# A change to a kernel

A Trainium2 kernel in raw Bass. Each change is traced through the code before it is run; then its result is given, and at the end why.

## The inputs

From the reference program:

~~~python
D_MODEL = 1024
BATCH = 1
SEQ = 256
DEPTH = 2
MEM_TOKENS = 256
HEAD_DIM = 64
ROPE_THETA = 500000.0
PARTIAL_ROT = HEAD_DIM // 4
Q_BLOCK = 128
RMS_EPS = 1e-6
LN_EPS = 1e-5
DSA_HEADS = 8
DSA_TOPK = 256
IDX_HEADS = 4
IDX_DIM = 64
MLA_HEADS = 8
MLA_Q_RANK = 384
MLA_KV_RANK = 256
MLA_NOPE = 64
MLA_ROPE = 32
MLA_V = 64
DIFF_HEADS = 4
DIFF_DIM = 64
SGU_CHUNK = 128
SGU_GROUPS = 8
SGU_WIDTH = 512
MEM_HEADS = 4
MEM_DIM = 128
N_BRANCH = 5
BRANCH_WIDTH = 512
SPLIT_SIZES = (
    DSA_HEADS * HEAD_DIM, HEAD_DIM, HEAD_DIM,
    IDX_HEADS * IDX_DIM, IDX_DIM, IDX_HEADS,
    MLA_Q_RANK, MLA_KV_RANK, MLA_ROPE,
    2 * DIFF_HEADS * DIFF_DIM, 2 * DIFF_HEADS * DIFF_DIM, DIFF_HEADS * 2 * DIFF_DIM,
    SGU_WIDTH, SGU_WIDTH,
    MEM_HEADS * MEM_DIM,
    N_BRANCH * BRANCH_WIDTH,
    N_BRANCH * D_MODEL,
)
IN_WIDTH = sum(SPLIT_SIZES)
DEPTH_2 = 1
D_MIX = D_MODEL
GLA_HEADS = 4
GLA_DV = (D_MIX // 2) // GLA_HEADS
GLA_DK = GLA_DV // 2
GLA_GATE_RANK = 16
def setup_inputs(seed=0):
    out = dict(first_inputs(seed))
    for name, value in second_inputs(seed + 1).items():
        if name != "x":
            out[name + "_2"] = value
    return out
def setup_inputs(seed=0):
    import zlib
    import numpy as np
    out = dict(_drawn_inputs(seed))
    spreads = {}
    factors = {'mla_q_norm_g': 8.0,
     'mla_kv_norm_g': 3.812,
     'diff_norm_g': 6.499,
     'sgu_ln_g': 7.255,
     'sgu_ln_b': 7.552,
     'sgu_b': 5.286,
     'mem_norm_g': 8.0,
     'b_gla_gate_2': 3.174,
     'g_gla_out_2': 3.339}
    for name, (base, spread) in spreads.items():
        noise = np.random.default_rng([zlib.crc32(name.encode()), seed]).standard_normal(out[name].shape)
        drawn = base * np.exp(spread * noise) if base else spread * noise
        out[name] = __import__('jax').numpy.asarray(drawn.astype(out[name].dtype))
    for name, factor in factors.items():
        out[name] = (out[name] * factor).astype(out[name].dtype)
    return out
~~~

## The kernel

This version passes the check below. Parts that the changes do not touch are left out, as marked.

~~~python
from contextlib import ExitStack
import numpy as np
import concourse.bass as bass
from concourse import mybir
F32 = mybir.dt.float32
F32R = mybir.dt.float32r
BF16 = mybir.dt.bfloat16
I32 = mybir.dt.int32
ALU = mybir.AluOpType
ACT = mybir.ActivationFunctionType
AX_X = mybir.AxisListType.X
P = 128
TILES = 2
TOK = P * TILES
BANK = 512
RAW_SLOTS = 4
# ... lines 17 to 23 left out
COL = dict(zip(NAMES, np.concatenate([[0], np.cumsum(WIDTHS)[:-1]]).tolist()))
# ... lines 25 to 35 left out
ADA_PARTS = 12
# ... lines 37 to 40 left out
        self.eng, self.sem, self.n = eng, sem, 0
    def did(self, ins):
        self.n += 1
        return ins.then_inc(self.sem, 1)
    def settle(self):
        if self.n:
            self.eng.wait_ge(self.sem, self.n)
# ... lines 48 to 59 left out
def unit(name, lhs, kc, src, n, pair=None, opens=True, closes=True):
    x = Record()
    x.name, x.lhs, x.kc, x.src, x.n, x.pair, x.opens, x.closes = name, lhs, kc, src, n, pair, opens, closes
    return x
def step(name, kind, after=(), before=None, narrow=False, j=0, kc=0, src=None, dst=None, gain=None, gain_ready=None, shift=None,
         scale=1.0, w=P, rows=P, b="", t=0, g=0, r=0, i=0, n=0, heads=()):
    s = Record()
    s.name, s.kind, s.after, s.before, s.narrow, s.j, s.kc, s.src, s.dst = name, kind, after, before, narrow, j, kc, src, dst
    s.gain, s.gain_ready, s.shift, s.scale, s.w, s.rows, s.b, s.t, s.g = gain, gain_ready, shift, scale, w, rows, b, t, g
# ... lines 69 to 79 stand in the diff
                x.pair, pairs = pairs % 2, pairs + 1
            x.turn = closed.get(x.pair, 0)
# ... lines 82 to 90 left out
            placed[x.name] = len(self.slabs)
        for s in steps:
# ... lines 93 to 99 stand in the diff
            assert n <= end, (s.name, lo, end)
            placed[s.name] = n
# ... lines 102 to 108 left out
        self.bank, self.seq, count, uses = {}, {}, {}, [0] * AUX
        narrow = 0
        for kind, s in self.order:
# ... lines 112 to 124 left out
        self.unit = {x.name: x for x in units}
# ... lines 126 to 162 left out
def take_bank(m, pe, k):
    if k.turn:
        pe.wait_ge(m.aux_done[k.bank], k.turn)
def aux_is_done(m, plan, name):
    k = plan.bank[name]
    return m.aux_done[k.bank], k.turn + 1
# ... lines 169 to 171 left out
def turn_blocks(m, pe, k, blocks, ready):
    take_bank(m, pe, k)
    for r in ready:
        pe.wait_ge(*r)
    for i, src in enumerate(blocks):
        last = pe.transpose(m.aux[0:src.shape[-1], k.bank, i * P:(i + 1) * P], src, m.ident[:, :])
    last.then_inc(m.aux_ready, 1)
# ... lines 179 to 188 left out
        last = act.activation(hi[:, k0:k0 + kn, :], m.aux[:, k.bank, 0:kn * TOK].rearrange("p (k n) -> p k n", n=TOK), ACT.Copy)
# ... lines 190 to 201 left out
        last = dve.tensor_tensor(lo[:, k0:k0 + kn, :], m.aux[:, k.bank, 0:kn * TOK].rearrange("p (k n) -> p k n", n=TOK),
                                 hi[:, k0:k0 + kn, :].bitcast(F32), ALU.subtract)
# ... lines 204 to 209 left out
def mean_square(dve, st, stats, out, src, width):
# ... lines 211 to 219 left out
    mean = stats[:, :, 2, 0]
# ... lines 221 to 227 stand in the diff
    plan = Plan([], steps)
    with nc.Block() as block:
        @block.sync
        def _(sp):
            sp.dma_start(m.mixed[:, :, :], mem[0].rearrange("(t p) d -> p t d", p=P)).then_inc(m.mem_in, 16)
            sp.dma_start(m.h[:, :, :], x[0].rearrange("(t p) d -> p t d", p=P)).then_inc(m.small_in, 16)
# ... lines 234 to 255 stand in the diff
            st.did(pool.memset(m.ident[:, :], 0.0))
# ... lines 257 to 274 left out
        def _(dve):
# ... lines 276 to 286 left out
            dve.memset(m.rel_bias[REL_BUCKETS:REL_BUCKETS + 1, :], 1.0).then_inc(m.ones_ready, 1)
# ... lines 288 to 294 stand in the diff
            dve.wait_ge(m.freqs, len(FREQ))
# ... lines 296 to 302 left out
            for out, quarter in ((m.sin_in, 0.0), (m.cos_in, 0.25)):
# ... lines 304 to 309 left out
                src = a
                for part in TWO_PI_PARTS:
                    st.did(dve.scalar_tensor_tensor(out[:, :, :], k, -part, src, ALU.mult, ALU.add))
                    st.settle()
                    src = out[:, :, :]
# ... lines 315 to 317 left out
                for op, turn in ((ALU.is_gt, -1.0), (ALU.is_lt, 1.0)):
                    st.did(dve.tensor_scalar(k, out[:, :, :], -turn * PI_BELOW, turn * float(np.float32(2 * np.pi)), op, ALU.mult))
                    st.settle()
# ... lines 321 to 331 stand in the diff
            act.activation(m.c_tanh, m.c_col, ACT.Tanh, scale=0.5).then_inc(m.gate_tanh, 1)
# ... lines 333 to 335 left out
            act.wait_ge(m.angles, 2)
# ... lines 337 to 343 left out
            act.activation(m.bias_out, m.aux[0:MOBA_HEADS, 0, 0:REL], ACT.Copy).then_inc(m.bias_rows_ready, 1)
        @block.tensor
        def _(pe):
            pe.wait_ge(m.consts, 1)
            for _, s in plan.order:
                turn_blocks(m, pe, plan.bank[s.name], split_blocks(s, m), [(m.normed, 1)])
            pe.wait_ge(*aux_is_done(m, plan, "mem0"))
# ... lines 351 to 366 stand in the diff
    def inw(name, col, n):
        return unit(name, "x", 8, part(w_in[l], col, n), n)
    us = [unit("memk", "mem", 8, part(mem_w_kv[l], 0, 512), 512), unit("memv", "mem", 8, part(mem_w_kv[l], 512, 512), 512)]
    us += [inw("u_" + n, COL[n], 512) for n in ("sv", "su", "eq", "dq", "dk", "dv")]
    us += [inw("u_p0", 0, 512), inw("u_p1", 512, 512), inw("u_p2", 1024, 512), inw("u_p3", 1536, 100)]
    def branch(b):
        n = BRANCHES[b]
        out = [inw("gate_" + b, COL["gates"] + 512 * n, 512)]
        for j in range(2):
            out += [inw(f"merge_{b}{j}", COL["merge"] + 1024 * n + 512 * j, 512),
# ... lines 377 to 384 stand in the diff
    return us
# ... lines 386 to 403 left out
def layer_steps(m):
    def region(name, n=512):
        return lambda t: m.proj[:, t, COL[name]:COL[name] + n]
    def split(name, kc, src, dst, after, before, gain=None, gain_ready=None):
        return [step(f"{name}{j}", "split", after=after, before=before, j=j, kc=kc, src=src, dst=dst, gain=gain,
                     gain_ready=gain_ready) for j in range(-(-kc // 2))]
    def turn(name, n, src, w, dst, rows, after, scale=1.0):
# ... lines 411 to 432 left out
    s += turn("iq", 2, region("iq", 256), P, m.iq, P, [("u_p1", 3), ("v_e10", 0)])
    s += [step(f"dots{2 * t + i}", "dots", after=[("iq0", 1)], t=t, heads=[i, i + 2]) for t in range(TILES) for i in range(2)]
# ... lines 435 to 441 stand in the diff
    s += turn("bk", 8, lambda t: m.kfull[:, t, :], 96, m.k["b"], 96, [("ukv1", 3), ("diff_mix", 0)])
# ... lines 443 to 450 stand in the diff
        steps = [s for k, s in plan.order if k == "score"]
# ... lines 452 to 473 left out
        last = act.activation(m.pexp[:, n % PEXP, i * w:(i + 1) * w], m.aux[:, k.bank, i * w:(i + 1) * w], ACT.Exp,
                              bias=m.neg_max[:, 4 * n + i:4 * n + i + 1], accum_out=m.sums[s.b][:, s.t, h:h + 1])
    last.then_inc(m.aux_done[k.bank], 1)
def keep_probs(m, act, plan, s):
# ... lines 478 to 481 left out
    act.activation(m.pt[:, hs, 0:c, :], m.aux[:, k.bank, :].rearrange("p (h c n) -> p h c n", c=c, n=P),
                   ACT.Copy).then_inc(m.aux_done[k.bank], 1)
def inverse_sums(m, dve, st, plan, att, s):
    n = len(s.heads)
    inv = m.inv[:, s.t, 0:n]
    for hs in groups(s.b, s.t):
        dve.wait_ge(*aux_is_done(m, plan, att.score_of[s.b, s.t, hs[0]].name))
    st.settle()
# ... lines 490 to 496 stand in the diff
    ropes_done = {r: plan.seq[r] + 1 for r in ROPES}
# ... lines 498 to 502 left out
    OUT = {"a": "aq", "b": "cq", "c": "dq", "d": "su", "e": "eq"}
# ... lines 504 to 528 left out
            return m.vb[:, c, 64 * h:64 * h + 64]
        return m.memv[:, c, 128 * h:128 * h + 128]
# ... lines 531 to 544 stand in the diff
                    turn_blocks(m, pe, plan.bank[s.name], split_blocks(s, m), src_ready)
                elif kind == "turn":
# ... lines 547 to 610 left out
        def _(act):
# ... lines 612 to 622 left out
            for kind, s in plan.order:
# ... lines 624 to 626 left out
                elif kind == "evac":
                    src = m.pairs[s.pair][:, :, 0:s.n]
                    done = m.dense_done[s.pair]
                    if s.name[:3] in ("mem", "u_s", "u_e", "u_d", "u_p", "uq0", "uq1"):
                        act.wait_ge(m.slab_used, plan.last_slab[s.name] + 1)
                        if s.name in ("memk", "memv"):
                            dst = {"memk": m.memk, "memv": m.memv}[s.name][:, :, :]
                        elif s.name[:2] == "uq":
                            c = COL["su"] + 512 * int(s.name[2])
                            dst = m.proj[:, :, c:c + s.n]
                        else:
                            c = 512 * int(s.name[3]) if s.name[:3] == "u_p" else COL[s.name[2:]]
                            dst = m.proj[:, :, c:c + s.n]
# ... lines 640 to 661 left out
                elif kind == "turn":
                    k = plan.bank[s.name]
                    act.wait_ge(m.aux_ready, k.n + 1)
                    if s.name[:2] == "bk":
                        act.wait_ge(m.diffed, TILES)
                    act.activation(s.dst[:, 2 * s.j:2 * s.j + 2, :],
                                   m.aux[0:s.rows, k.bank, :].rearrange("p (k n) -> p k n", n=TOK), ACT.Copy,
                                   scale=s.scale).then_inc(m.aux_done[k.bank], 1)
                elif kind == "score":
# ... lines 671 to 676 stand in the diff
            for sem_, n in ((m.small_in, 16), (m.sgu_in, 16), (m.small_in2, 32), (m.small_in3, 48), (m.small_in4, 32)):
                act.wait_ge(sem_, n)
        @block.gpsimd
        def _(pool):
            st = Steps(pool, m.pool_step)
            def rotate(x, heads, half, cos, sin, last_inc):
# ... lines 683 to 692 left out
                ins = pool.tensor_tensor(x, x, r, ALU.add)
                if last_inc is None:
                    st.did(ins)
                else:
                    ins.then_inc(last_inc, 1)
# ... lines 698 to 703 stand in the diff
                    pool.wait_ge(m.sgu_out, TILES)
                    pool.wait_ge(*unit_is_done(m, plan, "u_dq"))
# ... lines 706 to 731 left out
        def _(dve):
# ... lines 733 to 735 left out
            def weigh(s):
# ... lines 737 to 740 left out
                for i, h in enumerate(s.heads):
                    out = sc if h == 0 else m.index_work[:, s.t, 0:w]
                    st.settle()
                    ins = dve.tensor_scalar(out, m.aux[:, k.bank, i * w:(i + 1) * w], 0.0, m.wi[:, s.t, h:h + 1], ALU.max, ALU.mult)
# ... lines 745 to 752 left out
            def choose(t):
# ... lines 754 to 757 left out
                src = sc
                for i in range(TOPK // 8):
# ... lines 760 to 763 left out
                    src = work
# ... lines 765 to 769 left out
            for kind, s in plan.order:
# ... lines 771 to 838 left out
                elif kind == "value":
# ... lines 840 to 843 left out
                    if s.b != "c":
                        dst = m.proj[:, s.t, COL[OUT[s.b]]:COL[OUT[s.b]] + 512].rearrange("p (h d) -> p h d", d=d)
                        dve.tensor_tensor(dst, bank, inv.unsqueeze(2).to_broadcast([P, n, d]), ALU.mult)\
                           .then_inc(m.aux_done[k.bank], 1)
                    else:
                        dst = m.diff_o[:, s.t, :, :, :][:, s.g, :, :]
# ... lines 850 to 902 left out
                elif kind == "evac" and s.name[:4] == "out_":
                    i, u = outs.index(s.name), s.pair
                    src = m.pairs[u]
                    mx = m.mixed[:, :, 512 * (i % 2):512 * (i % 2) + 512]
# ... lines 907 to 928 left out
REL = 384
REL_BUCKETS, REL_MAX_DIST = 32, 128
# ... lines 931 to 942 left out
def second_units(w_in, w_out, w_ff1, w_ff2):
    def part(w, col, n, row=0):
        return lambda k0, kn: w[row + k0 * P:row + (k0 + kn) * P, col:col + n].rearrange("(k p) n -> p k n", p=P)
    us = [unit("w_" + c, "x", 8, part(w_in[0], COL_2[c], n), n)
# ... lines 947 to 960 left out
def second_steps(m):
    def split(name, kc, src, dst, after, before, scale=None, shift=None, narrow=False):
        return [step(f"{name}{j}", "shifted" if scale is not None else "split", after=after, before=before, j=j, kc=kc, src=src,
                     dst=dst, gain=scale, shift=shift, gain_ready=None, narrow=narrow) for j in range(-(-kc // 2))]
    def turn(name, n, src, dst, after, scale=1.0):
        return [step(f"{name}{j}", "turn", after=after, j=j, src=src, dst=dst, scale=scale) for j in range(n // 2)]
    def region(c):
# ... lines 968 to 973 stand in the diff
    s += [step("gla_mul", "gla_mul", after=[("gla_sum2", 0), ("gla_decay", 0), ("w_gq", 0)])]
    for n, src, dst in (("qa", m.qa, m.qa_t), ("ka", m.ka, m.ka_t), ("qb", m.qb, m.qb_t)):
# ... lines 976 to 986 left out
    for j in range(FF_PARTS):
        s += split(f"hid{j}_", 4, lambda t: m.th[:, t, :], f"hid{j % 2}", [(f"up{j}", 1 if j < FF_PARTS - 1 else 1)],
# ... lines 989 to 995 stand in the diff
    def wait_uses(eng, banks):
        for b in banks:
            eng.wait_ge(m.aux_done[b], max(k.turn for k in plan.bank.values() if k.bank == b) + 1)
# ... lines 999 to 1003 left out
        return slice(64 * r, 64 * r + 64)
# ... lines 1005 to 1013 stand in the diff
            sp.wait_ge(m.sgu_in, 16)
            for t in range(TILES):
                sp.wait_ge(m.normed, 3 + t)
                sp.dma_start(out[0, t * P:(t + 1) * P, :], m.mixed[:, t, :]).then_inc(m.mem_in, 16)
            sp.wait_ge(m.mem_in, 16 * TILES)
        @block.tensor
        def _(pe):
            pe.wait_ge(m.consts, 1)
            for kind, s in plan.order:
# ... lines 1023 to 1035 left out
                elif kind == "turn":
                    ready = {"mq": [unit_is_done(m, plan, "w_mq")], "mk": [unit_is_done(m, plan, "w_mk")]}\
# ... lines 1038 to 1043 stand in the diff
                elif kind == "gla_z":
                    take_bank(m, pe, k)
                    pe.wait_ge(*aux_is_done(m, plan, "gg"))
                    pe.wait_ge(m.small_in3, 32)
# ... lines 1048 to 1121 left out
                elif kind == "value":
                    take_bank(m, pe, k)
                    for hs in groups(s.b, s.t):
                        pe.wait_ge(*aux_is_done(m, plan, att.probs_of[s.b, s.t, hs[0]].name))
                    pe.wait_ge(*unit_is_done(m, plan, "w_mv"))
                    for i, h in enumerate(s.heads):
                        v = COL_2["mv"] + 64 * h
                        for c in range(s.t + 1):
                            last = pe.matmul(m.aux[:, k.bank, i * 64:(i + 1) * 64], m.pt[:, h, c, :], m.proj_2[:, c, v:v + 64],
                                             start=c == 0, stop=c == s.t)
# ... lines 1132 to 1148 stand in the diff
                k = plan.bank.get(s.name) if kind not in ("slab", "evac") else None
                if kind == "slab":
                    if s.i + LEAD < len(plan.slabs):
                        split_high(m, act, plan.slabs[s.i + LEAD])
                elif kind == "evac" and s.name == "w_gr":
                    act.wait_ge(m.slab_used, plan.last_slab[s.name] + 1)
                    act.activation(m.th[:, :, :], m.pairs[s.pair], ACT.Tanh, scale=0.5).then_inc(m.gate_tanh, 1)
# ... lines 1156 to 1164 left out
                elif kind == "shifted":
                    k0, kn = split_cols(s, m)
                    act.wait_ge(m.shifted, plan.seq[s.name] + 1)
                    act.activation(m.lhs[s.dst][0][:, k0:k0 + kn, :], m.shift_tmp[:, s.j % 2, :, :], ACT.Copy).then_inc(m.shifted_hi, 1)
                elif kind == "turn":
# ... lines 1170 to 1175 stand in the diff
                elif kind == "gla_z":
                    act.wait_ge(m.gla_log, 1)
                    act.activation(m.th[:, 0, :], m.th[:, 0, :], ACT.Exp).then_inc(m.gla_log, 1)
                    act.wait_ge(m.gla_log, 3)
                    act.activation(m.th[:, 0, :], m.th[:, 0, :], ACT.Ln).then_inc(m.gla_log, 1)
# ... lines 1181 to 1186 left out
                elif kind == "gla_decay":
                    act.wait_ge(m.aux_ready, k.n + 1)
                    act.activation(m.decay, m.aux[:, k.bank, 0:8], ACT.Exp).then_inc(m.aux_done[k.bank], 1)
                elif kind == "inner":
                    act.wait_ge(m.aux_ready, k.n + 1)
                    act.activation(m.inner[:, s.r, :, :], m.aux[:, k.bank, :].rearrange("p (b n) -> p b n", n=P), ACT.Copy)\
                       .then_inc(m.aux_done[k.bank], 1)
                elif kind == "score":
# ... lines 1195 to 1201 stand in the diff
            st = Steps(pool, m.pool_step)
            st.did(pool.memset(m.from_start, 1.0))
# ... lines 1204 to 1231 left out
        def _(dve):
# ... lines 1233 to 1252 left out
            for kind, s in plan.order:
                k = plan.bank.get(s.name) if kind not in ("slab", "evac") else None
                if kind == "slab":
                    if s.i + LEAD < len(plan.slabs):
                        split_low(m, dve, plan.slabs[s.i + LEAD])
# ... lines 1258 to 1264 stand in the diff
                    norm(2, into_mixed(1), None)
# ... lines 1266 to 1322 left out
                elif kind == "gla_norm":
# ... lines 1324 to 1335 left out
                    st.settle()
# ... lines 1337 to 1343 stand in the diff
                    st.settle()
                    dve.scalar_tensor_tensor(o, m.th[:, :, :], 0.5, o, ALU.mult, ALU.mult).then_inc(m.gla_normed, 1)
                elif kind == "score":
                    maxima(m, dve, plan, att, s)
                elif kind == "value":
                    inv = inverse_sums(m, dve, st, plan, att, s)
                    dve.wait_ge(m.aux_ready, k.n + 1)
                    dve.tensor_tensor(m.mixed[:, s.t, 512:1024].rearrange("p (h d) -> p h d", d=64),
                                      m.aux[:, k.bank, :].rearrange("p (h d) -> p h d", d=64),
                                      inv.unsqueeze(2).to_broadcast([P, 8, 64]), ALU.mult).then_inc(m.aux_done[k.bank], 1)
                elif kind == "evac" and (s.name[0] == "y" or (s.name[:4] == "down" and s.closes)):
# ... lines 1355 to 1361 stand in the diff
                    dve.wait_ge(*unit_is_done(m, plan, s.name))
                    st.did(dve.tensor_tensor(m.h[:, :, c:c + 512], m.h[:, :, c:c + 512], m.th[:, :, :], ALU.add))
                elif kind == "evac" and s.name[:2] == "up":
                    dve.wait_ge(m.dense_done[2], s.turn + 1)
                    dve.tensor_tensor(m.th[:, :, :], m.th[:, :, :], m.th[:, :, :], ALU.mult).then_inc(m.gated, 1)
            norm(6, lambda t, r: dve.scalar_tensor_tensor(m.mixed[:, t, :], m.h[:, t, :], r, m.row_pt, ALU.mult, ALU.mult)
                 .then_inc(m.normed, 1), (m.sgu_in, 16))
def allocate(nc, ctx, depth):
    def sb(name, shape, dt=F32):
        return ctx.enter_context(nc.sbuf_tensor("b_" + name, shape, dt))
# ... lines 1372 to 1385 stand in the diff
    m.memk = kv[:, 0:1024].rearrange("p (t n) -> p t n", t=TILES)
# ... lines 1387 to 1394 left out
    m.pexp = sb("pexp", [P, PEXP, BANK])
    m.th = sb("th", [P, TILES, 512])
# ... lines 1397 to 1408 left out
    m.upto = sb("upto", [P, P])
    m.kk = sb("kk", [P, TILES, 2 * P])
# ... lines 1411 to 1417 stand in the diff
        at[0] += n
        if dims:
            names = "abc"[:len(dims)]
            kw = dict(zip(names, dims))
            return c.rearrange(f"p ({' '.join(names)}) -> p {' '.join(names)}", **kw)
        return c
    m.gain, m.qgain, m.kvgain = cut(8), cut(3), cut(2)
# ... lines 1425 to 1430 left out
    m.neg_max = cut(4 * 22)
    m.lam, m.lam_init, m.one_less_lam = cut(8), cut(depth), cut(depth)
# ... lines 1433 to 1438 stand in the diff
    m.freq = flat[:, 0:n]
    m.angle, m.turns, m.sin_in, m.cos_in = (flat[:, n + i * 2 * n:n + (i + 1) * 2 * n].rearrange("p (t n) -> p t n", t=TILES)
                                            for i in range(4))
    m.pos_i = small2[:, 64:66].bitcast(I32)
    m.dense = ctx.enter_context(nc.psum_tensor("dense", [P, 4, BANK], F32))
# ... lines 1444 to 1456 stand in the diff
    m.inner = m.qk_b[:, 8:12, :].rearrange("p k n -> p (k n)").rearrange("p (r b n) -> p r b n", r=2, b=4)
    m.state = m.qk_b[:, 12:15, :].rearrange("p k (b n) -> p k b n", b=2)
    m.w_gate = m.qk_b[0:GATE_RANK, 15, :]
    m.row_pt = pt[:, 0:1024]
    m.gate_a = m.sg[:, :, :].rearrange("p t n -> p (t n)")
# ... lines 1462 to 1464 left out
    m.ada_row = nc.dram_tensor("ada_row", [6144], F32, kind="Internal").ap()
    m.bias_rows = nc.dram_tensor("bias_rows", [MOBA_HEADS, REL], F32, kind="Internal").ap()
    m.consts = sem("consts")
    m.arrived = [sem(f"arrived{i}") for i in range(RAW_SLOTS)]
    m.dense_done = [sem(f"dense_done{i}") for i in range(3)]
    m.aux_done = [sem(f"aux_done{i}") for i in range(AUX)]
    m.freqs, m.diffed, m.sgu_out, m.hi_ready, m.lo_ready, m.slab_used = (sem(n) for n in ("freqs", "diffed", "sgu_out", "hi_ready", "lo_ready", "slab_used"))
    m.aux_ready, m.turned_hi, m.normed, m.small_in, m.small_in2, m.small_in3 = (sem(n) for n in ("aux_ready", "turned_hi", "normed", "small_in", "small_in2", "small_in3"))
    m.small_in4, m.mem_in, m.sgu_in, m.sgu_normed, m.low_rank, m.roped = (sem(n) for n in ("small_in4", "mem_in", "sgu_in", "sgu_normed", "low_rank", "roped"))
# ... lines 1474 to 1481 stand in the diff
        ctx.enter_context(nc.allow_non_contiguous_dma(reason="gains and biases by feature, a few KB"))
# ... lines 1483 to 1498 stand in the diff
        "w_ada_2", "b_ada_2", "g_mix_2", "w_in_2", "w_gla_gate_2", "b_gla_gate_2", "g_gla_out_2", "rel_bias_2", "w_out_2", "g_mlp_2",
        "w_ff1_2", "w_ff2_2", "g_final_2"]
def kernel(**inputs):
# ... lines 1502 to 1506 left out
    ins = {n: nc.dram_tensor(f"in_{n}_dram", a.shape, mybir.dt.from_np(a.dtype), kind="ExternalInput").ap() for n, a in arrays.items()}
# ... lines 1508 to 1511 left out
~~~

## The check

Each version is built for the chip and then run in the instruction-level simulator with its race detector on. The run must end, and the outputs must be finite and agree with the reference within bounds. A version can fail by a data race, a semaphore race, a deadlock, NaN or inf, wrong values, a read of memory that it has not written, or a refusal by the build. The simulator fills memory that was never written with NaN and refuses most reads of bytes that still belong to an earlier tile.

## Change 1, to the kernel above

~~~diff
--- before.py
+++ after.py
@@ -69,11 +69,12 @@
     s.r, s.i, s.n, s.heads = r, i, n, heads
     return s
 HAS_BANK = {"split", "turn", "score", "probs", "value", "sgu_w", "sgu_z", "dots",
-            "shifted", "turn_gg", "gla_z", "gla_sum", "gla_decay", "inner", "state", "gla_o"}
+            "shifted", "turn_gg", "gla_z", "gla_sum", "gla_decay", "inner", "state", "gla_o",
+            "ada_sum", "ada_rows"}
 class Plan:
     def __init__(self, units, steps, rate=1):
         self.units, self.slabs, self.order = units, [], []
-        begin, placed, at, load, closed = {}, {}, {}, {}, {}
+        begin, placed, at, load, closed = {}, {"start": 0}, {}, {}, {}
         pairs = 0
         for x in units:
             if x.pair is None:
@@ -93,7 +94,7 @@
             lo = max([placed[a] + gap for a, gap in s.after], default=0)
             end = begin[s.before] if s.before else len(self.slabs)
             n = lo
-            if s.kind in HAS_BANK and s.before is None:
+            if s.kind in HAS_BANK and s.kind != "ada_sum" and s.before is None:
                 while load.get(n, 0) >= rate and n < len(self.slabs):
                     n += 1
                 load[n] = load.get(n, 0) + 1
@@ -221,7 +222,7 @@
     st.did(dve.tensor_tensor(out, mean, mean, ALU.mult))
     st.settle()
     st.did(dve.tensor_tensor(out, out, stats[:, :, 2, 1], ALU.add))
-def setup_block(nc, m, x, mem, positions, mem_norm_g, c, w_ada, b_ada, rel_bias, buckets):
+def setup_block(nc, m, x, mem, positions, mem_norm_g, c, rel_bias, buckets):
     def mem_src(t):
         return m.mixed[:, t, :]
     steps = [step(f"mem{j}", "split", j=j, kc=8, src=mem_src, dst="mem", gain=m.gain, gain_ready=(m.small_in, 48)) for j in range(4)]
@@ -234,22 +235,12 @@
             sp.dma_start(m.gain[:, :], mem_norm_g.rearrange("(k p) -> p k", p=P)).then_inc(m.small_in, 16)
             sp.dma_start(m.pos_i[:, :], positions.rearrange("o (t p) -> p (o t)", p=P)).then_inc(m.small_in, 16)
             sp.dma_start(m.c_col, c[0].rearrange("(k p) -> p k", p=P)).then_inc(m.small_in2, 16)
-            sp.dma_start(m.ada_sum, b_ada).then_inc(m.small_in3, 16)
             sp.dma_start(m.buckets, buckets).then_inc(m.small_in4, 16)
             sp.dma_start(m.rel_bias[0:REL_BUCKETS, :], rel_bias).then_inc(m.small_in4, 16)
-            for i in range(4 * ADA_PARTS):
-                n, k = i // 4, 2 * (i % 4)
-                if i >= RAW_SLOTS:
-                    sp.wait_ge(m.slab_used, i - RAW_SLOTS + 1)
-                sp.dma_start(m.raw[:, i % RAW_SLOTS, :].rearrange("p (k n) -> p k n", n=512),
-                             w_ada[0][k * P:(k + 2) * P, 512 * n:512 * n + 512].rearrange("(k p) n -> p k n", p=P))\
-                  .then_inc(m.arrived[i % RAW_SLOTS], 16)
             sp.wait_ge(m.bias_rows_ready, 1)
             sp.dma_start(m.bias_rows, m.bias_out).then_inc(m.bias_in, 16)
-            sp.wait_ge(m.dense_done[0], ADA_PARTS)
-            sp.dma_start(m.ada_row.unsqueeze(0), m.ada_sum).then_inc(m.bias_in, 16)
             sp.wait_ge(m.small_in, 48)
-            sp.wait_ge(m.bias_in, 32)
+            sp.wait_ge(m.bias_in, 16)
         @block.gpsimd
         def _(pool):
             st = Steps(pool, m.pool_step)
@@ -288,7 +279,8 @@
             dve.wait_ge(m.gate_tanh, 1)
             st.did(dve.scalar_tensor_tensor(m.c_tanh, m.c_tanh, 1.0, m.c_col, ALU.add, ALU.mult))
             st.settle()
-            dve.tensor_scalar(m.c_tanh, m.c_tanh, 0.5, None, ALU.mult).then_inc(m.c_ready, 1)
+            st.did(dve.tensor_scalar(m.c_silu[:, :], m.c_tanh, 0.5, None, ALU.mult))
+            st.did(dve.memset(m.ones_col[:, :], 1.0))
             for _, s in plan.order:
                 split_lo(m, dve, plan, s)
             dve.wait_ge(m.small_in, 48)
@@ -321,11 +313,6 @@
                     st.did(dve.tensor_tensor(out[:, :, :], out[:, :, :], k, ALU.add))
                     st.settle()
                 dve.tensor_scalar(out[:, :, :], out[:, :, :], PI_BELOW, -PI_BELOW, ALU.min, ALU.max).then_inc(m.angles, 1)
-            dve.wait_ge(m.small_in3, 16)
-            for n in range(ADA_PARTS):
-                dve.wait_ge(m.slab_used, 4 * n + 4)
-                part = m.ada_sum[:, 512 * n:512 * n + 512]
-                dve.tensor_tensor(part, part, m.dense[0:1, n % 4, :], ALU.add).then_inc(m.dense_done[0], 1)
         @block.scalar
         def _(act):
             act.wait_ge(m.small_in2, 16)
@@ -351,16 +338,6 @@
             pe.wait_ge(m.small_in4, 32)
             pe.wait_ge(m.ones_ready, 1)
             pe.matmul(m.aux[0:MOBA_HEADS, 0, 0:REL], m.rel_bias, m.buckets, start=True, stop=True).then_inc(m.aux_ready, 1)
-            pe.wait_ge(m.c_ready, 1)
-            for i in range(4 * ADA_PARTS):
-                n, k = i // 4, 2 * (i % 4)
-                if n >= 4 and k == 0:
-                    pe.wait_ge(m.dense_done[0], n - 3)
-                pe.wait_ge(m.arrived[i % RAW_SLOTS], 16 * (i // RAW_SLOTS + 1))
-                for j in range(2):
-                    last = pe.matmul(m.dense[0:1, n % 4, :], m.c_tanh[:, k + j:k + j + 1],
-                                     m.raw[:, i % RAW_SLOTS, 512 * j:512 * j + 512], start=k + j == 0, stop=k + j == 7)
-                last.then_inc(m.slab_used, 1)
 def layer_units(m, l, w_in, mem_w_kv, mla_w_uq, mla_w_ukv, w_branch, w_out):
     def part(w, col, n):
         return lambda k0, kn: w[k0 * P:(k0 + kn) * P, col:col + n].rearrange("(k p) n -> p k n", p=P)
@@ -377,8 +354,9 @@
                     unit(f"out_{b}{j}", "og", 4, part(w_branch[l, n], 512 * j, 512), 512)]
         return out
     gate_c, *rest_c = branch("c")
-    us += branch("e") + branch("d") + [gate_c]
+    us += branch("e") + branch("d")
     us += [unit("uq0", "qn", 3, part(mla_w_uq[l], 0, 512), 512), unit("uq1", "qn", 3, part(mla_w_uq[l], 512, 256), 256)]
+    us += [gate_c]
     us += [unit(f"ukv{j}", "kvn", 2, part(mla_w_ukv[l], 512 * j, 512), 512) for j in range(2)]
     us += rest_c + branch("a") + branch("b")
     us += [unit(f"res{j}", "mx", 8, part(w_out[l], 512 * j, 512), 512) for j in range(2)]
@@ -435,7 +413,7 @@
     s += [step("top0", "topk", after=[("dots1", 1)], t=0), step("top1", "topk", after=[("dots3", 1)], t=1)]
     s += [step("low_rank", "low_rank", after=[("u_p3", 0)])]
     s += split("qn", 3, region("cq", 384), "qn", [("low_rank", 2), ("out_d1", 0)], "uq0", m.qgain, (m.small_in2, 32))
-    s += split("kvn", 2, region("ckv", 256), "kvn", [("low_rank", 2)], "ukv0", m.kvgain, (m.small_in2, 32))
+    s += split("kvn", 2, region("ckv", 256), "kvn", [("low_rank", 2), ("uq1", 0)], "ukv0", m.kvgain, (m.small_in2, 32))
     s += attention_steps("a", lambda t: [("top1", 3), ("v_c11", 0)], 2)
     s += [step("rope_b", "rope", after=[("ukv1", 0)])]
     s += turn("bq", 8, lambda t: m.proj[:, t, COL["su"]:COL["su"] + 768], 96, m.q["b"], 96, [("ukv1", 3), ("diff_mix", 0)], scale=96.0 ** -0.5)
@@ -443,8 +421,12 @@
     s += attention_steps("b", lambda t: [("bk3", 1)], 2)
     for b in "edcab":
         s += [step("mix_" + b, "gate", after=[("gate_" + b, 0)], b=b)]
-        s += split("og_" + b, 4, lambda t: m.th[:, t, :], "og", [("mix_" + b, 2)] + ([("uq1", 0)] if b == "c" else []), f"out_{b}0")
+        s += split("og_" + b, 4, lambda t: m.th[:, t, :], "og", [("mix_" + b, 2)] + ([("ukv1", 0)] if b == "c" else []), f"out_{b}0")
     s += split("mx", 8, lambda t: m.mixed[:, t, :], "mx", [("out_b1", 0)], "res0")
+    for i in range(8 * m.ada_parts):
+        s.append(step(f"ada{i}", "ada", after=[("start", 2 * i + 1)], i=i))
+        if i % 8 == 7:
+            s.append(step(f"ada_sum{i // 8}", "ada_sum", after=[("start", 2 * i + 3)], i=i // 8))
     return s
 class Attention:
     def __init__(self, plan):
@@ -490,7 +472,7 @@
     st.did(dve.reciprocal(inv, m.sums[s.b][:, s.t, s.heads[0]:s.heads[0] + n]))
     st.settle()
     return inv
-def layer_block(nc, m, l, weights, small):
+def layer_block(nc, m, l, weights, small, w_ada):
     (norm_g, mla_q_norm_g, mla_kv_norm_g, diff_lambda, diff_norm_g, sgu_ln_g, sgu_ln_b, sgu_w, sgu_b) = small
     plan = Plan(layer_units(m, l, *weights), layer_steps(m), rate=1)
     ROPES = {"rope_d": 1, "rope_a": 2, "rope_b": 3}
@@ -531,14 +513,29 @@
     with nc.Block() as block:
         @block.sync
         def _(sp):
+            parts = w_ada[0].rearrange("k (l n) -> l k n", l=m.depth)[l]
             for s in plan.slabs:
                 load_slab(m, sp, plan, s)
+                i = (s.i - 6) // 2
+                if s.i % 2 == 0 and 0 <= i < 8 * m.ada_parts:
+                    if i:
+                        sp.wait_ge(m.ada_used, i)
+                    sp.dma_start(m.ada_w[:, :], parts[P * (i % 8):P * (i % 8) + P, 512 * (i // 8):512 * (i // 8) + 512])\
+                      .then_inc(m.ada_in, 16)
         @block.tensor
         def _(pe):
             pe.wait_ge(m.consts, 1)
             for kind, s in plan.order:
                 if kind == "slab":
                     multiply(m, pe, plan, s, lhs_ready(s.unit) if s.first else [])
+                elif kind == "ada_sum":
+                    k = plan.bank[s.name]
+                    take_bank(m, pe, k)
+                    pe.wait_ge(m.ada_used, 8 * s.i + 8)
+                    for i in range(4):
+                        last = pe.matmul(m.aux[:, k.bank, i:i + 1], m.ada_acc[:, i * P:(i + 1) * P], m.ones_col[:, :],
+                                         start=True, stop=True)
+                    last.then_inc(m.aux_ready, 1)
                 elif kind == "split":
                     src_ready = {"x": [(m.normed, 1)], "q": [(m.low_rank, 1)], "k": [(m.low_rank, 1)], "m": [(m.mixed_up, len(outs))],
                                  "o": [(m.gated, gates[s.name[3]] + 1 if s.name[0] == "o" else 0)]}[s.name[0]]
@@ -671,6 +668,11 @@
                     exponentials(m, act, plan, att, s)
                 elif kind == "probs":
                     keep_probs(m, act, plan, s)
+                elif kind == "ada_sum":
+                    k = plan.bank[s.name]
+                    act.wait_ge(m.aux_ready, k.n + 1)
+                    act.activation(m.ada[:, bass.ds(l, 1), 4 * s.i:4 * s.i + 4], m.aux[:, k.bank, 0:4].unsqueeze(1), ACT.Copy)\
+                       .then_inc(m.aux_done[k.bank], 1)
                 elif kind == "diff_mix":
                     act.wait_ge(m.lam_ready, 2)
                     act.activation(m.lam[:, 2:4], m.lam[:, 0:2], ACT.Exp).then_inc(m.lam_ready, 1)
@@ -698,6 +700,18 @@
             def heads_of(c, n, w, lo, hi):
                 return m.proj[:, :, c:c + n * w].rearrange("p t (h d) -> p t h d", d=w)[:, :, :, lo:hi]
             for kind, s in plan.order:
+                if kind == "ada":
+                    chunk = s.i % 8
+                    pool.wait_ge(m.ada_in, 16 * s.i + 16)
+                    if chunk == 0:
+                        if s.i:
+                            pool.wait_ge(m.aux_ready, plan.bank[f"ada_sum{s.i // 8 - 1}"].n + 1)
+                        pool.tensor_scalar(m.ada_acc[:, :], m.ada_w[:, :], m.c_silu[:, 0:1], None, ALU.mult).then_inc(m.ada_used, 1)
+                    else:
+                        st.did(pool.tensor_scalar(m.ada_w[:, :], m.ada_w[:, :], m.c_silu[:, chunk:chunk + 1], None, ALU.mult))
+                        st.settle()
+                        pool.wait_ge(m.ada_used, s.i)
+                        pool.tensor_tensor(m.ada_acc[:, :], m.ada_acc[:, :], m.ada_w[:, :], ALU.add).then_inc(m.ada_used, 1)
                 if kind != "rope":
                     continue
                 if s.name == "rope_d":
@@ -968,6 +982,7 @@
         return lambda t: m.proj_2[:, t, COL_2[c]:COL_2[c] + 512]
     s = [step("norm_in", "norm_in")]
     s += split("x", 8, lambda t: m.mixed[:, t, :], "x", [], "w_gg", m.scale_a, m.shift_a)
+    s += [step("ada_rows", "ada_rows", after=[("w_gg", 0)])]
     s += [step("gg", "turn_gg", after=[("w_gg", 1)]), step("gla_z", "gla_z", after=[("gg", 1)])]
     s += [step(f"gla_sum{i}", "gla_sum", after=[("gla_z", 2)], i=i) for i in range(3)]
     s += [step("gla_decay", "gla_decay", after=[("gla_z", 2)])]
@@ -989,7 +1004,7 @@
                    f"down{j}_0", narrow=True)
     return s
 def second_block(nc, m, weights, small, out):
-    (final_norm_g, g_mix, w_gla_gate, b_gla_gate, g_gla_out, g_mlp, g_final) = small
+    (final_norm_g, b_ada, g_mix, w_gla_gate, b_gla_gate, g_gla_out, g_mlp, g_final) = small
     plan = Plan(second_units(*weights), second_steps(m), rate=2)
     att = Attention(plan)
     ups = [x.name for k, x in plan.order if k == "evac" and x.name.startswith("up")]
@@ -1005,9 +1020,17 @@
     with nc.Block() as block:
         @block.sync
         def _(sp):
+            ada = [m.ada_row[i * 1024:(i + 1) * 1024] for i in range(6)]
             sp.dma_start(m.row_pt, final_norm_g.partition_broadcast(P)).then_inc(m.small_in2, 16)
             for s in plan.slabs:
                 load_slab(m, sp, plan, s)
+                if s.last and s.unit.name == "w_mk":
+                    sp.wait_ge(*aux_is_done(m, plan, "ada_rows"))
+                    sp.dma_start(m.ada_row.rearrange("(k p) -> k p", p=P), m.ada_t).then_inc(m.gates_out, 16)
+                if s.last and s.unit.name == "w_mv":
+                    sp.wait_ge(m.gates_out, 16)
+                    sp.dma_start(m.gate_a, ada[2].partition_broadcast(P)).then_inc(m.gates_in, 16)
+                    sp.dma_start(m.gate_m, ada[5].partition_broadcast(P)).then_inc(m.gates_in, 16)
                 if s.last and s.unit.name == "y1":
                     sp.wait_ge(m.aux_ready, plan.bank["v_m10"].n + 1)
                     sp.dma_start(m.row_pt, g_final.partition_broadcast(P)).then_inc(m.sgu_in, 16)
@@ -1038,6 +1061,8 @@
                         .get(s.name[:2], [(m.gla_scaled, 1)])
                     blocks = [s.src(t)[:, (2 * s.j + i) * P:(2 * s.j + i + 1) * P] for i in range(2) for t in range(TILES)]
                     turn_blocks(m, pe, k, blocks, ready)
+                elif kind == "ada_rows":
+                    turn_blocks(m, pe, k, [m.ada_cols], [(m.ada_in, 1)])
                 elif kind == "turn_gg":
                     c = COL_2["gg"]
                     turn_blocks(m, pe, k, [m.proj_2[:, t, c:c + GATE_RANK] for t in range(TILES)], [unit_is_done(m, plan, "w_gg")])
@@ -1132,17 +1157,13 @@
                     last.then_inc(m.aux_ready, 1)
         @block.scalar
         def _(act):
-            ada = [m.ada_row[i * 1024:(i + 1) * 1024] for i in range(6)]
-            for dst, src in ((m.shift_a, ada[0]), (m.scale_a, ada[1]), (m.g_mix, g_mix[0]), (m.shift_m, ada[3]), (m.scale_m, ada[4]),
-                             (m.g_mlp, g_mlp[0])):
+            for dst, src in ((m.ada_bias, b_ada[0]), (m.g_mix, g_mix[0]), (m.g_mlp, g_mlp[0])):
                 act.dma_start(dst, src.rearrange("(k p) -> p k", p=P)).then_inc(m.small_in, 16)
             act.dma_start(m.w_gate, w_gla_gate[0]).then_inc(m.small_in3, 16)
             act.dma_start(m.b_gate, b_gla_gate[0].partition_broadcast(P)).then_inc(m.small_in3, 16)
             act.dma_start(m.bias, bass.AP(tensor=m.bias_rows.tensor, offset=0, ap=[[1, P], [REL, MOBA_HEADS], [1, TOK]]))\
                .then_inc(m.bias_in, 16)
             act.dma_start(m.g_out, g_gla_out[0].partition_broadcast(P)).then_inc(m.small_in4, 16)
-            act.dma_start(m.gate_a, ada[2].partition_broadcast(P)).then_inc(m.small_in4, 16)
-            act.dma_start(m.gate_m, ada[5].partition_broadcast(P)).then_inc(m.small_in4, 16)
             for i in range(LEAD):
                 split_high(m, act, plan.slabs[i])
             for kind, s in plan.order:
@@ -1170,6 +1191,9 @@
                     act.wait_ge(m.aux_ready, k.n + 1)
                     act.activation(s.dst[:, 2 * s.j:2 * s.j + 2, :], m.aux[:, k.bank, :].rearrange("p (k n) -> p k n", n=TOK), ACT.Copy,
                                    scale=s.scale).then_inc(m.aux_done[k.bank], 1)
+                elif kind == "ada_rows":
+                    act.wait_ge(m.aux_ready, k.n + 1)
+                    act.activation(m.ada_t, m.aux[0:48, k.bank, 0:P], ACT.Copy).then_inc(m.aux_done[k.bank], 1)
                 elif kind == "turn_gg":
                     act.wait_ge(m.aux_ready, k.n + 1)
                     act.activation(m.gg_t, m.aux[0:GATE_RANK, k.bank, 0:TOK], ACT.Copy).then_inc(m.aux_done[k.bank], 1)
@@ -1195,7 +1219,7 @@
                     exponentials(m, act, plan, att, s)
                 elif kind == "probs":
                     keep_probs(m, act, plan, s)
-            for sem_, n in ((m.small_in, 96), (m.small_in3, 32), (m.small_in4, 48), (m.bias_in, 16)):
+            for sem_, n in ((m.small_in, 48), (m.small_in3, 32), (m.small_in4, 16), (m.bias_in, 16)):
                 act.wait_ge(sem_, n)
         @block.gpsimd
         def _(pool):
@@ -1258,7 +1282,9 @@
                 elif kind == "norm_in":
                     norm(0, lambda t, r: st.did(dve.scalar_tensor_tensor(m.h[:, t, :], m.h[:, t, :], r, m.row_pt, ALU.mult, ALU.mult)),
                          (m.small_in2, 16))
-                    dve.wait_ge(m.small_in, 96)
+                    dve.wait_ge(m.small_in, 48)
+                    dve.tensor_tensor(m.ada_cols, m.ada_cols, m.ada_bias, ALU.add).then_inc(m.ada_in, 1)
+                    dve.wait_ge(m.ada_in, 1)
                     for scale, g in ((m.scale_a, m.g_mix), (m.scale_m, m.g_mlp)):
                         st.did(dve.scalar_tensor_tensor(scale, scale, 1.0, g, ALU.add, ALU.mult))
                     st.settle()
@@ -1337,7 +1363,7 @@
                     r = m.rs[:, 8:16].rearrange("p (t h) -> p t h", t=TILES)
                     st.did(dve.tensor_tensor(o, o, r.unsqueeze(3).to_broadcast([P, TILES, 4, 128]), ALU.mult))
                     st.settle()
-                    dve.wait_ge(m.small_in4, 48)
+                    dve.wait_ge(m.small_in4, 16)
                     o = m.mixed[:, :, 0:512]
                     st.did(dve.tensor_tensor(o, o, m.g_out.unsqueeze(1).to_broadcast([P, TILES, 512]), ALU.mult))
                     dve.wait_ge(*unit_is_done(m, plan, "w_gr"))
@@ -1355,7 +1381,7 @@
                     c = 512 * int(s.name[-1])
                     gate = (m.gate_a if s.name[0] == "y" else m.gate_m)[:, c:c + 512]
                     dve.wait_ge(m.slab_used, plan.last_slab[s.name] + 1)
-                    dve.wait_ge(m.small_in4, 48)
+                    dve.wait_ge(m.gates_in, 32)
                     st.settle()
                     dve.tensor_tensor(m.th[:, :, :], m.pairs[s.pair], gate.unsqueeze(1).to_broadcast([P, TILES, 512]), ALU.mult)\
                        .then_inc(m.dense_done[s.pair], 1)
@@ -1372,14 +1398,17 @@
     def sem(name):
         return ctx.enter_context(nc.semaphore(name))
     m = Record()
+    m.depth = depth
     m.raw = sb("raw", [P, RAW_SLOTS, SLAB])
     m.wh = sb("wh", [P, SPLIT_SLOTS, SLAB], F32R)
     m.wl = sb("wl", [P, SPLIT_SLOTS, SLAB], F32R)
     xh, xl = sb("xh", [P, 8, TOK], F32R), sb("xl", [P, 8, TOK], F32R)
     mh, ml = sb("mh", [P, 8, TOK], F32R), sb("ml", [P, 8, TOK], F32R)
     gh, gl = sb("gh", [P, 4, TOK], F32R), sb("gl", [P, 4, TOK], F32R)
-    kh, kl = sb("kh", [P, 2, TOK], F32R), sb("kl", [P, 2, TOK], F32R)
-    m.lhs = {"x": (xh, xl), "mx": (xh, xl), "mem": (mh, ml), "m": (xh, xl), "hid0": (mh[:, 0:4, :], ml[:, 0:4, :]), "hid1": (mh[:, 4:8, :], ml[:, 4:8, :]), "og": (gh, gl), "qn": (gh[:, 0:3, :], gl[:, 0:3, :]), "kvn": (kh, kl)}
+    m.lhs = {"x": (xh, xl), "mx": (xh, xl), "m": (xh, xl), "mem": (mh, ml), "hid0": (mh[:, 0:4, :], ml[:, 0:4, :]),
+             "hid1": (mh[:, 4:8, :], ml[:, 4:8, :]), "og": (gh, gl), "qn": (gh[:, 0:3, :], gl[:, 0:3, :]),
+             "kvn": (gh[:, 0:2, :], gl[:, 0:2, :])}
+    m.ada_w, m.ada_acc = sb("ada_w", [P, 512]), sb("ada_acc", [P, 512])
     m.h = sb("h", [P, TILES, 1024])
     m.proj = sb("proj", [P, TILES, PROJ])
     kv = sb("kv", [P, 2560])
@@ -1411,7 +1440,7 @@
     m.rot = m.proj[:, :, COL["sv"] + 256:COL["sv"] + 512]
     m.diff_g = sb("diff_g", [P, P])
     m.lam_in = sb("lam_in", [P, 256])
-    small = sb("small", [P, 448])
+    small = sb("small", [P, 441])
     at = [0]
     def cut(n, *dims):
         c = small[:, at[0]:at[0] + n]
@@ -1433,6 +1462,13 @@
     m.pos = cut(2)
     m.cos_p, m.sin_p, m.cos_m, m.sin_m = cut(32, TILES, 16), cut(32, TILES, 16), cut(64, TILES, 32)[:, :, :], None
     small2 = sb("small2", [P, 66])
+    m.ada_parts = ADA_PARTS // depth
+    m.ada = sb("ada", [P, depth, 4 * m.ada_parts])
+    m.c_silu, m.ones_col = cut(8), cut(1)
+    m.ada_bias = m.pexp[:, 0, 0:48]
+    cols = m.ada[:, :, :].rearrange("p l n -> p (l n)")
+    m.shift_a, m.scale_a, m.shift_m, m.scale_m = (cols[:, 8 * i:8 * i + 8] for i in (0, 1, 3, 4))
+    m.ada_cols = cols
     m.sin_m = small2[:, 0:64].rearrange("p (t n) -> p t n", t=TILES)
     n = 24
     flat = m.th[:, :, :].rearrange("p t n -> p (t n)")
@@ -1444,13 +1480,13 @@
     m.aux = ctx.enter_context(nc.psum_tensor("aux", [P, AUX, BANK], F32))
     m.pairs = [m.dense[:, 0:2, :], m.dense[:, 2:4, :], m.aux[:, 0:2, :]]
     flat = m.proj[:, :, :].rearrange("p t n -> p (t n)")
-    m.ada_sum, m.buckets, m.rel_bias = flat[0:1, 0:6144], flat[0:REL_BUCKETS + 1, 6144:6144 + REL], flat[0:REL_BUCKETS + 1, 6528:6536]
+    m.buckets, m.rel_bias = flat[0:REL_BUCKETS + 1, 6144:6144 + REL], flat[0:REL_BUCKETS + 1, 6528:6536]
     m.bias_out, m.c_col, m.c_tanh = flat[0:MOBA_HEADS, 6536:6536 + REL], flat[:, 6920:6928], flat[:, 6928:6936]
     m.proj_2 = flat[:, 0:TILES * PROJ_2].rearrange("p (t n) -> p t n", t=TILES)
     m.bias = flat[:, 6176:8224].rearrange("p (h n) -> p h n", h=MOBA_HEADS)
     m.gate_m = flat[:, 8224:9248]
-    m.shift_a, m.scale_a, m.g_mix, m.shift_m, m.scale_m, m.g_mlp, m.decay = (flat[:, 9248 + 8 * i:9256 + 8 * i] for i in range(7))
-    m.chunk_ones = flat[:, 9304:9306]
+    m.g_mix, m.g_mlp, m.decay = (flat[:, 9248 + 8 * i:9256 + 8 * i] for i in range(3))
+    m.chunk_ones, m.ada_t = flat[:, 9272:9274], flat[0:48, 9280:9408]
     m.log_decay, m.qa, m.ka, m.kb, m.qb = (kv[:, 512 * i:512 * i + 512].rearrange("p (t n) -> p t n", t=TILES) for i in range(5))
     m.qa_t, m.ka_t, m.qb_t = m.qk_a[:, 0:2, :], m.qk_a[:, 2:4, :], m.qk_a[:, 4:6, :]
     m.backward, m.gg_t = m.qk_a[:, 6, 0:P], m.qk_a[0:GATE_RANK, 7, :]
@@ -1474,8 +1510,9 @@
     m.chosen, m.max_ready, m.lam_ready, m.gate_tanh, m.gated, m.mixed_up = (sem(n) for n in ("chosen", "max_ready", "lam_ready", "gate_tanh", "gated", "mixed_up"))
     m.dve_step, m.act_step, m.pool_step, m.gla_log, m.gla_scaled, m.gla_normed = (sem(n) for n in ("dve_step", "act_step", "pool_step", "gla_log", "gla_scaled", "gla_normed"))
     m.tables, m.masked, m.shifted, m.shifted_hi, m.bias_in, m.bias_rows_ready = (sem(n) for n in ("tables", "masked", "shifted", "shifted_hi", "bias_in", "bias_rows_ready"))
-    m.ones_ready, m.c_ready, m.angles = (sem(n) for n in ("ones_ready", "c_ready", "angles"))
-    m.cleared = range(m.arrived[0].num, m.angles.num + 1)
+    m.ones_ready, m.ada_in, m.angles = (sem(n) for n in ("ones_ready", "ada_in", "angles"))
+    m.gates_out, m.gates_in, m.ada_used = (sem(n) for n in ("gates_out", "gates_in", "ada_used"))
+    m.cleared = range(m.arrived[0].num, m.ada_used.num + 1)
     return m
 def network(nc, depth, ins, out):
     with ExitStack() as ctx:
@@ -1483,16 +1520,16 @@
         m = allocate(nc, ctx, depth)
         m.q, m.k = {}, {}
         m.lam_inits = [0.8 - 0.6 * float(np.exp(-0.3 * l)) for l in range(depth)]
-        setup_block(nc, m, *[ins[n] for n in ("x", "mem", "positions", "mem_norm_g", "c_2", "w_ada_2", "b_ada_2", "rel_bias_2", "buckets")])
+        setup_block(nc, m, *[ins[n] for n in ("x", "mem", "positions", "mem_norm_g", "c_2", "rel_bias_2", "buckets")])
         nc.all_engine_barrier(sems_to_clear=m.cleared)
         with nc.Fori(0, depth) as l:
             layer_block(nc, m, l, [ins[n] for n in ("w_in", "mem_w_kv", "mla_w_uq", "mla_w_ukv", "w_branch", "w_out")],
                         [ins[n] for n in ("norm_g", "mla_q_norm_g", "mla_kv_norm_g", "diff_lambda", "diff_norm_g", "sgu_ln_g",
-                                          "sgu_ln_b", "sgu_w", "sgu_b")])
+                                          "sgu_ln_b", "sgu_w", "sgu_b")], ins["w_ada_2"])
             nc.all_engine_barrier(sems_to_clear=m.cleared)
         m.q, m.k = {"m": m.qk_b[:, 0:4, :]}, {"m": m.qk_b[:, 4:8, :]}
         second_block(nc, m, [ins[n] for n in ("w_in_2", "w_out_2", "w_ff1_2", "w_ff2_2")],
-                     [ins[n] for n in ("final_norm_g", "g_mix_2", "w_gla_gate_2", "b_gla_gate_2", "g_gla_out_2", "g_mlp_2", "g_final_2")],
+                     [ins[n] for n in ("final_norm_g", "b_ada_2", "g_mix_2", "w_gla_gate_2", "b_gla_gate_2", "g_gla_out_2", "g_mlp_2", "g_final_2")],
                      out)
 _INS = ["x", "mem", "positions", "norm_g", "w_in", "mla_q_norm_g", "mla_kv_norm_g", "mla_w_uq", "mla_w_ukv", "diff_lambda",
         "diff_norm_g", "sgu_ln_g", "sgu_ln_b", "sgu_w", "sgu_b", "mem_norm_g", "mem_w_kv", "w_branch", "w_out", "final_norm_g", "c_2",
~~~

### Trace

1. Hunks in order.
- `HAS_BANK` gains `ada_sum` and `ada_rows`; `placed` gains `"start": 0`; `ada_sum` skips the rate limit.
- `setup_block` drops the `w_ada` matvec, its `ada_sum`/`ada_row` DMAs and `c_ready`. DVE now writes `c_silu` and `ones_col`; `bias_in` target is 16.
- `gate_c` moves behind `uq0`/`uq1`; `kvn` waits for `uq1`, `og_c` for `ukv1`.
- 48 `ada` steps and 6 `ada_sum` steps per layer: SP loads `ada_w`, Pool accumulates `ada_acc`, PE sums into an aux bank, ACT writes `m.ada`. Semaphores `ada_in`, `ada_used`.
- Second block: `ada_rows` transposes `ada_cols`; ACT writes `ada_t`; SP stores `ada_row` and loads the gates (`gates_out`, `gates_in`). `small_in` becomes 48, `small_in4` 16.
- Allocation: `kh`/`kl` removed and `kvn` aliased to `gh`/`gl`; `ada_w`, `ada_acc`, `ada` added; `small` 448 to 441; `proj` views moved.

2. Removed setup waits. The `dense_done`, `slab_used`, `arrived` and `small_in3` waits served only the removed matvec. `bias_in` now has one printed DMA, and the wait is 16. The `c_silu` and `ones_col` writes are `st.did`, with later `st.settle()` calls in the angle loop, then `all_engine_barrier`. Their first readers are in the layer block.

3. Feature mapping. Layer l, part g, column i sums `ada_acc[:, i*P:(i+1)*P]` over partitions, giving feature 3072l + 512g + 128i + m on partition m. It is stored at `m.ada[:, l, 4g+i]`, flat column 24l + 4g + i, which is feature // 128. Columns 0-7, 8-15, 24-31 and 32-39 are shift_a, scale_a, shift_m and scale_m, and `b_ada` as `(k p) -> p k` has the same layout. `c_silu[:, chunk]` holds c[128·chunk + p], and weight rows start at `P * (i % 8)`. They agree.

4. Pool chain. Trip 0: DMA 0 raises `ada_in` to 16; Pool writes `ada_acc`, `ada_used` = 1. Trip 1: SP waits `ada_used` 1 and loads; Pool waits 32, scales in place, settles, waits `ada_used` 1, adds, and `ada_used` = 2. Trip 8: Pool waits 144 and the `aux_ready` of `ada_sum0` before overwriting `ada_acc`. Trip 47: SP waits 47, Pool waits 768. Only one `ada_w` DMA is ever in flight, so the shared-semaphore hazard of overlapping DMAs in the Trainium skill's page "DMA: Bandwidth & Descriptors" does not arise. Pool-to-Pool reads have explicit semaphore waits.

5. Could SP, Pool and PE wait in a ring? `ada_sum0` stands before slab 17 and needs load 7, issued after `load_slab` of slab 20. With four raw slots that needs slab 16 split. ACT and DVE have by then passed slab event 16 and split through 16+LEAD; PE has used slabs through 16. Load 7 can go. In the other direction, SP at load 9 (after slab 24) waits for `ada8`, which waits for `ada_sum0`, and that needs only slabs through 16, already loaded. The last pair: load 47 rides on slab 100, with `ada_sum5` at 97, the same distance. Slab total: branches alone give 5 × 16 = 80, and the memory and input units over 40, so slab 100 exists. Ropes at position n sit behind `ada` steps at positions up to n, which depend on splits near n+1. A rope consumer such as `bq` is three slabs later, so no ring closes there.

6. `ada_sum` on PE: fp32 `ada_acc` [128,128] against `ones_col` [128,1], output one column of a bank. Four `start=True` matmuls touch one bank; each is a complete sum, and later starts clear bits, not data. The skill's PSUM page says the bytes remain readable. ACT reads [P,1,4] into [P,1,4]. Shapes are legal, and PSUM is never given to GpSimd.

7. Aliased `gh`. Sequence: `og_d` used by out_d, `qn` by uq0/uq1, then `kvn` by ukv0/ukv1, then `og_c`. `qn` has lower bound `placed["out_d1"]`, equal to begin of uq0; `n <= end` holds. `kvn` lands at the end of uq1, four slabs before ukv0. `og_c` has lower bound max(gate_c + 2, ukv1), and out_c0 begins four merge slabs after ukv1. Is an ACT or DVE overwrite ordered after the last matmul that reads the buffer? The split's PE transposes follow those matmuls in program order and signal `aux_ready`; matmuls complete in program order. The splitters consume that transposed bank, so the overwrite comes later. Their exact wait lines are left out.

8. uq evacuation is earlier, uq0's into `su` and uq1's into the columns behind it. Branch d's value in `su` is read by `mix_d`, which feeds `og_d` and out_d before the uq0 matmuls. The evacuation follows `slab_used` of uq0, so it comes after that chain. Whether another hidden view shares those columns is not printed.

9. Second block, `ada_cols`. DVE adds the bias and raises `ada_in`, then overwrites scale_a and scale_m in place. PE's transpose waits for `ada_in` 1, raised before those writes: can it read while DVE writes? `ada_rows` stands after w_gg, and w_gg's matmuls need the shifted x, which DVE makes after `st.settle()` on the scale writes. The path through the split orders them. The transposed scale rows are altered, yet only chunks 2 and 5 of `ada_row`, the gates, are read.

10. `ada_bias` lives in `pexp[:, 0, 0:48]`. Its DMA is covered by `small_in` 48 (three DMAs). Slot 0 is overwritten by exponentials that need DVE maxima issued after DVE's own wait on `ada_in` 1. Ordered.

11. Gate path. `ada_t` is `flat[0:48, 9280:9408]`; if PROJ is the sum of the widths before the gates, 4708, `flat` has 9416 columns, so it fits, clear of `chunk_ones` 9272:9274 and `decay` 9264:9272. The transpose of [128,48] lands in `aux[0:48, bank, 0:128]`, as read. SP waits for `aux_done`, stores, waits `gates_out` 16, loads both gates; DVE waits `gates_in` 32, both in full. Could SP's wait after w_mk starve w_gg? The x split is `before` w_gg with no other unit needed. The unit order itself is left out, as is whether w_mk precedes w_mv.

12. Space. `kh`+`kl` free 4096 bytes per partition; `ada_w`+`ada_acc` take 4096; `ada` adds 192 and `small` drops 28: +164 bytes. The total cannot be formed, nor can the sum of the cuts to 441. `cleared` reaches `ada_used`, so the new semaphores restart in each layer.

13. Weighing. No printed line leads to a failure. The riskiest new access is the PE read of `ada_cols` beside the in-place scale writes, closed by the `st.settle()` before the shifted split that feeds w_gg. Remaining doubt lies in unit order, hidden aliases and the tight allocation. The forecast is a pass.

Verdict before the run: it passes the check (chance of passing: 77 in 100).

### Result

The version passed the check.

## Why change 1 passed

A near version deadlocked:

~~~text
DeadlockException: Deadlock detected!
simulate(): machine quiescent with 10 timeline(s) still parked — deadlock:
  Core 0: SP waits for PL, PL waits for PE, PE waits for ACT, ACT waits for SP.
  The program has branches, so an instruction said to be still to come may never run.
  Core 0: SP is stuck at I-9359 (FusedRegOps, just before kernel.py:523): ada_used (Sem153) is 16 and must be >= 17. PL I-4981 (TensorScalarPtr, kernel.py:709) adds 1 on each pass of its loop, and PL is stuck in that loop at I-5067; 47 more instructions would add to it.
[cut]
~~~

From that version to this one:

~~~diff
--- before.py
+++ after.py
@@ -95,5 +95,5 @@
             end = begin[s.before] if s.before else len(self.slabs)
             n = lo
-            if s.kind in HAS_BANK and s.before is None:
+            if s.kind in HAS_BANK and s.kind != "ada_sum" and s.before is None:
                 while load.get(n, 0) >= rate and n < len(self.slabs):
                     n += 1
~~~

The part most easily broken is the ring between the `ada` stream and the slab stream, because SP issues both in one order. The exemption `s.kind != "ada_sum"` keeps it open.

With it, `ada_sum1` stands at 2·15+3 = 33. SP's load 17 comes after slab 6+2·17 = 40 and first waits `ada_used` 17. That increment is `ada16`'s. For `ada16`, chunk 0, Pool waits for the `aux_ready` of `ada_sum1`. At position 33 PE has only slabs up to 32 behind it, and SP issued those long before. In general, for parts 0 to 4 (part 5 has no later load that waits for it), part g stands at 16g+17 and the blocking load follows slab 16g+24, a margin of seven slabs.

The near version let `while load.get(n, 0) >= rate` push `ada_sum` later. Its message fits: `ada_used` is 16 and must be >= 17; SP waits for Pool, Pool for PE, PE for ACT, ACT for SP. Likely PE stood before the displaced `ada_sum1`, waiting for ACT, and ACT for a slab that SP had not yet loaded. The displaced position is not printed.

The deciding rule comes from the code: the sum that frees `ada_acc` must stand no later than the slabs SP loads before it blocks on it. The message agrees with it.

On a chip. No chip run of this version is shown, and a pass in the simulator leaves that open.

The trace in hindsight. Step 3 writes c where the column of `c_silu` holds silu of c, which leaves its mapping unchanged. Step 5 decided it: it put `ada_sum0` before slab 17, the blocking load 9 after slab 24, and found that only slabs through 16 are needed. Those numbers hold only because of the rate exemption, which step 1 listed but step 5 did not name as the closing line; step 13 then ranked the `ada_cols` read as the riskiest access. Recounted and agreeing: `ada_in` 768, load 47 on slab 100, `ada_sum5` at 97, 164 bytes, 9416 columns.

The pass settles, for the simulator, the doubts on hidden aliases, the cuts within 441, the space total and the unit order behind `gates_out`. Steps 7, 8, 11 and 12 leaned on left-out lines; so did step 5, on `load_slab` and `LEAD`.

To carry over. When a side stream of loads shares an issuing queue with the main stream and waits for a consumer in the main order, compare the consumer's final position, after any rate limit moves it, with the last main load issued before that wait.
